# A change to a kernel

A Trainium2 kernel in Tile. Each change is traced through the code before it is run; then its result is given, and at the end why.

## The inputs

From the reference program:

~~~python
D_MODEL = 1024
BATCH = 1
SEQ = 512
DEPTH = 2
GRID_W = 64
CTX_LEN = 256
MIX_WIDTH = D_MODEL
RET_WIDTH = MIX_WIDTH // 2
POOL_WIDTH = MIX_WIDTH - RET_WIDTH
RET_HEADS = 4
RET_HEAD_DIM = RET_WIDTH // RET_HEADS
RET_CHUNK = 128
POOL_WINDOWS = (2, 4, 8, 16)
POOL_GROUPS = len(POOL_WINDOWS)
POOL_GROUP_DIM = POOL_WIDTH // POOL_GROUPS
IN_PROJ_WIDTH = 4 * RET_WIDTH + POOL_WIDTH
IN_PROJ_SPLITS = (RET_WIDTH, 2 * RET_WIDTH, 3 * RET_WIDTH, 4 * RET_WIDTH)
N_GROUPS = 4
EXPERTS_PER_GROUP = 8
N_EXPERTS = N_GROUPS * EXPERTS_PER_GROUP
TOP_K = 2
EXPERT_FF = D_MODEL // 2
MOE_BLOCK = 128
ROPE_BASE = 10000.0
NORM_EPS = 1e-6
kernel_name = "hybrid_retention_pool_hmoe_dit"
_drawn_inputs = setup_inputs
def setup_inputs(seed: int = 0) -> dict:
    key = jax.random.key(seed)
    ks = jax.random.split(key, 24)
    f32 = jnp.float32
    def nrm(k, shape, scale):
        return jax.random.normal(k, shape, f32) * scale
    gamma0 = 1.0 - 2.0 ** (-5.0 - np.arange(RET_HEADS, dtype=np.float32))
    logit0 = jnp.asarray(np.log(gamma0 / (1.0 - gamma0)), f32)
    return {
        "x": nrm(ks[0], (BATCH, SEQ, D_MODEL), 1.0),
        "c": nrm(ks[1], (BATCH, D_MODEL), 1.0),
        "ctx": nrm(ks[2], (BATCH, CTX_LEN, D_MODEL), 1.0),
        "c_ctx": nrm(ks[3], (D_MODEL,), 1.0),
        "ada_w": nrm(ks[4], (DEPTH, D_MODEL, 6 * D_MODEL), 0.5 * D_MODEL ** -0.5),
        "ada_b": nrm(ks[5], (DEPTH, 6 * D_MODEL), 0.02),
        "norm1_g": 1.0 + nrm(ks[6], (DEPTH, D_MODEL), 0.1),
        "w_in": nrm(ks[7], (DEPTH, D_MODEL, IN_PROJ_WIDTH), D_MODEL ** -0.5),
        "decay_fwd": logit0[None, :] + nrm(ks[8], (DEPTH, RET_HEADS), 0.05),
        "decay_bwd": logit0[None, :] + nrm(ks[9], (DEPTH, RET_HEADS), 0.05),
        "pool_w": nrm(ks[10], (DEPTH, POOL_GROUPS, POOL_GROUP_DIM, POOL_GROUP_DIM), POOL_GROUP_DIM ** -0.5),
        "pool_scale": 1.0 + nrm(ks[11], (DEPTH, POOL_WIDTH), 0.1),
        "w_out": nrm(ks[12], (DEPTH, MIX_WIDTH, D_MODEL), MIX_WIDTH ** -0.5),
        "norm2_g": 1.0 + nrm(ks[13], (DEPTH, D_MODEL), 0.1),
        "router_g_w": nrm(ks[14], (DEPTH, D_MODEL, N_GROUPS), D_MODEL ** -0.5),
        "router_g_b": nrm(ks[15], (DEPTH, N_GROUPS), 0.01),
        "router_e_w": nrm(ks[16], (DEPTH, D_MODEL, N_EXPERTS), D_MODEL ** -0.5),
        "router_e_b": nrm(ks[17], (DEPTH, N_EXPERTS), 0.01),
        "exp_w_gate": nrm(ks[18], (DEPTH, N_EXPERTS, D_MODEL, EXPERT_FF), D_MODEL ** -0.5),
        "exp_w_up": nrm(ks[19], (DEPTH, N_EXPERTS, D_MODEL, EXPERT_FF), D_MODEL ** -0.5),
        "exp_w_down": nrm(ks[20], (DEPTH, N_EXPERTS, EXPERT_FF, D_MODEL), EXPERT_FF ** -0.5),
        "final_norm_g": 1.0 + nrm(ks[21], (D_MODEL,), 0.1),
    }
def setup_inputs(seed=0):
    import zlib
    import numpy as np
    out = dict(_drawn_inputs(seed))
    spreads = {}
    factors = {'router_g_b': 32.017, 'router_e_b': 6.64}
    for name, (base, spread) in spreads.items():
        noise = np.random.default_rng([zlib.crc32(name.encode()), seed]).standard_normal(out[name].shape)
        drawn = base * np.exp(spread * noise) if base else spread * noise
        out[name] = __import__('jax').numpy.asarray(drawn.astype(out[name].dtype))
    for name, factor in factors.items():
        out[name] = (out[name] * factor).astype(out[name].dtype)
    return out
~~~

## The kernel

This version passes the check below. Parts that the changes do not touch are left out, as marked.

~~~python
import math
from contextlib import ExitStack
import concourse.bass as bass
import concourse.tile as tile
from concourse import mybir
from concourse._compat import with_exitstack
F32 = mybir.dt.float32
F16 = mybir.dt.float16
BF16 = mybir.dt.bfloat16
I32 = mybir.dt.int32
U32 = mybir.dt.uint32
AF = mybir.ActivationFunctionType
ALU = mybir.AluOpType
AX = mybir.AxisListType
ET = mybir.EngineType
D = 1024
NLAT = 512
NCTX = 256
DEPTH = 2
H = 4
KC = 8
NE = 32
FF = 512
CAP = 96
WS = 64.0
IWS = 1.0 / WS
VS = 1024.0
EPS = 1e-6
KSC = 128.0 ** -0.5
WINS = (2, 4, 8, 16)
NG = 14
NR = 7
CF0 = 522
ADA_PE = [0, 1, 2, 3, 4, 4, 6, 6, 8, 8, 10, 12, 12, 14, 16, 18]
ADA_DVE = [5, 7, 9, 11, 13, 15, 17, 18]
@with_exitstack
def kernel_body(ctx: ExitStack, tc: tile.TileContext, a: dict, out: bass.AP):
    nc = tc.nc
    pc = ctx.enter_context(tc.tile_pool(name="const", bufs=1))
    pg = ctx.enter_context(tc.tile_pool(name="g", bufs=NG))
    prw = ctx.enter_context(tc.tile_pool(name="r", bufs=NR))
    pw = ctx.enter_context(tc.tile_pool(name="w", bufs=10))
    ps_ = ctx.enter_context(tc.tile_pool(name="s", bufs=6))
    pp = ctx.enter_context(tc.tile_pool(name="p", bufs=8, space=bass.MemoryType.PSUM))
    pd = ctx.enter_context(tc.tile_pool(name="d", bufs=1, space=bass.MemoryType.DRAM))
    ctx.enter_context(tc.manual_schedule())
    def G(shape, dt, name):
        return pg.tile(shape, dt, name=name, tag="G")
    def R(shape, dt, name):
        return prw.tile(shape, dt, name=name, tag="R")
    def W(shape, dt, name="wt"):
        return pw.tile(shape, dt, name=name, tag="W")
    def S(shape, dt=F32, name="st"):
        return ps_.tile(shape, dt, name=name, tag="S")
    def P(shape, name="pt"):
        return pp.tile(shape, F32, name=name, tag="P")
    V, A, Q, T = nc.vector, nc.scalar, nc.gpsimd, nc.tensor
    modr = [pd.tile([6, 2, D], F32, name=f"modr{l}") for l in range(DEPTH)]
    xs = [pd.tile([6 * 128, D], F32, name=f"xs{l}") for l in range(DEPTH)]
    hs = [pd.tile([(6 - 2 * l) * 128, 2 * D], F16, name=f"hs{l}") for l in range(DEPTH)]
    items = []
    def ada_item(l, s, c):
        if s == 0:
            return ("ada", l, s, c), a["ada0"][l, c], [128, 4, 512]
        return ("ada", l, s, c), a["ada_w"][l, :, 2048:4096].rearrange("(p c) f -> p c f", c=KC)[:, c, :], [128, 2048]
    def mod_item(l, sec, q):
        return ("mod", l, sec, q), a["ada_w"][l, :, sec * D:(sec + 1) * D].rearrange(
            "(p c) f -> p c f", c=KC)[:, 2 * q:2 * q + 2, :], [128, 2, D]
    def win_item(l, g, hf):
        return ("win", l, g, hf), a["w_in"][l, g, hf * 512:(hf + 1) * 512, :].rearrange(
            "(c p) f -> p c f", p=128), [128, 4, 512]
    def wout_item(l, n, hf):
        return ("wout", l, n, hf), a["w_out"][l, hf * 512:(hf + 1) * 512, n * 512:(n + 1) * 512].rearrange(
            "(c p) f -> p c f", p=128), [128, 4, 512]
    def exp_item(l, e, m, hf):
        if m < 2:
            src = a[("exp_w_gate", "exp_w_up")[m]][l, e, hf * 512:(hf + 1) * 512, :].rearrange(
                "(p c) f -> p c f", c=4)
            return ("exp", l, e, m, hf), src, [128, 4, 512]
        src = a["exp_w_down"][l, e, hf * 256:(hf + 1) * 256, :].rearrange("(c p) f -> p c f", p=128)
        return ("exp", l, e, m, hf), src, [128, 2, 1024]
    MATS = [4, 0, 1, 2, 3]
# ... lines 83 to 112 left out
    def pump():
        while st["nl"] < len(items) and st["nl"] - st["ng"] < st["depth"]:
            key, src, shape = items[st["nl"]]
            t = R(shape, F32, "raw")
            nc.sync.dma_start(out=t, in_=src)
            raws[key] = t
            st["nl"] += 1
    def get(*key):
        assert items[st["ng"]][0] == key, (items[st["ng"]][0], key)
        if key not in raws:
            st["depth"] = max(st["depth"], 1)
            pump()
        t = raws.pop(key)
        st["ng"] += 1
        return t
    cf = pc.tile([128, a["cf"].shape[1]], F32, name="cf")
    cvt = pc.tile([128, 80], F32, name="cv")
# ... lines 130 to 132 left out
    sel = pc.tile([128, KC, 32], F32, name="sel")
    x_src = a["x"][0]
    c_src = a["ctx"][0]
    def x_tile_src(i):
        return x_src[i * 128:(i + 1) * 128, :] if i < 4 else c_src[(i - 4) * 128:(i - 3) * 128, :]
# ... lines 138 to 147 left out
    def cslice(n):
        nonlocal o_
        r = cf[:, o_:o_ + n]
        o_ += n
        return r
# ... lines 153 to 163 left out
    sinT = cslice(512)
    assert o_ == a["cf"].shape[1]
    par = pc.tile([128, a["par"].shape[1]], F32, name="par")
    rw = par[:, 0:2 * KC * 36].rearrange("p (l c n) -> p l c n", l=2, c=KC)
# ... lines 168 to 171 left out
    ones_c = pc.tile([128, 1], F32, name="ones_c")
    V.memset(ones_c, 1.0 / 128.0)
    mhalf = pc.tile([128, 8], F32, name="mhalf")
    V.memset(mhalf, -0.5)
    ones32 = pc.tile([128, 32], F32, name="ones32")
    V.memset(ones32, 1.0)
    ones16 = pc.tile([128, 128], F16, name="ones16")
    V.memset(ones16, 1.0)
    tri16 = pc.tile([128, 128], F16, name="tri16")
    ident16 = pc.tile([128, 128], F16, name="ident16")
    zero16 = pc.tile([1, 128], F16, name="zero16")
    V.memset(zero16, 0.0)
    dpos = pc.tile([128, 128], F32, name="dpos")
    dneg = pc.tile([128, 128], F32, name="dneg")
    lg = pc.tile([128, 16], F32, name="lg")
    nlg = pc.tile([128, 16], F32, name="nlg")
    lg128 = pc.tile([128, 16], F32, name="lg128")
    cdec = pc.tile([128, 16], F32, name="cdec")
    kdec = pc.tile([128, 16], F32, name="kdec")
    def decay_tables():
        lgx = pc.tile([128, 4, 16], F32, name="lgx")
        u, z, z2, acc = (lgx[:, i, :] for i in range(4))
        V.tensor_scalar(u, dec, -1.0, None, op0=ALU.mult)
        V.tensor_tensor(u, u, dec, op=ALU.max)
        A.activation(u, u, AF.Exp, scale=-1.0)
        V.tensor_scalar(z, u, 2.0, None, op0=ALU.add)
        V.reciprocal(z, z)
        V.tensor_tensor(z, z, u, op=ALU.mult)
        V.tensor_tensor(z2, z, z, op=ALU.mult)
# ... lines 201 to 206 left out
        V.tensor_tensor(acc, acc, z, op=ALU.mult)
        V.tensor_scalar(lg, dec, 0.0, None, op0=ALU.min)
        V.scalar_tensor_tensor(lg, acc, -2.0, lg, op0=ALU.mult, op1=ALU.add)
        V.tensor_scalar(nlg, lg, -1.0, None, op0=ALU.mult)
        V.tensor_scalar(lg128, lg, 128.0, None, op0=ALU.mult)
# ... lines 212 to 215 left out
    abT = [pc.tile([128, 16, 2], F32, name=f"abT{l}") for l in range(DEPTH)]
# ... lines 217 to 240 left out
        V.tensor_tensor(bt, pt, bt, op=ALU.add)
# ... lines 242 to 247 left out
    def expert_order(bt, lo, hi):
        bp = W([128, 512], F32, "adap")
        V.tensor_copy(bp[lo:hi].rearrange("q (c p) -> q p c", c=4), bt[lo:hi].rearrange("q (p c) -> q p c", c=4))
        return bp
# ... lines 252 to 313 left out
    def ada_columns():
        while ada_late:
            l, q, bt = ada_late.pop(0)
            tp = P([128, 2, 2, 2], "abp")
            for m in range(4):
                T.matmul(tp[:, m // 2, m % 2, :], lhsT=bt[:, m * 128:(m + 1) * 128], rhs=colsel, start=True, stop=True)
            o = abT[l].rearrange("p (s q m) v -> p s q m v", s=2, q=4)[:, :, q]
            ad = adac[:, l].rearrange("p k (q m) -> p k q m", q=4)
            for sec in range(2):
                V.tensor_tensor(o[:, sec], tp[:, sec], ad[:, sec, q].unsqueeze(2).to_broadcast([128, 2, 2]), op=ALU.add)
            V.scalar_tensor_tensor(o[:, 1], o[:, 1], 1.0, ad[:, 2, q].unsqueeze(2).to_broadcast([128, 2, 2]),
                                   op0=ALU.add, op1=ALU.mult)
    def mod_rows(l, sec, nv=2, tmp_=True):
        t = (R if tmp_ else G)([128, nv, D], F32, "modrow")
        nc.scalar.dma_start(out=t, in_=modr[l][sec, 0:nv].unsqueeze(0).to_broadcast([128, nv, D]))
        return t
    rwa = pc.tile([128, 2, KC, 36], F32, name="rwa")
    rba = pc.tile([128, 2, 36], F32, name="rba")
    def rms(xin, eng=None):
        sq = W([128, D], BF16, "sqj")
        ss = S([128, 1], F32, "ss")
        A.activation(sq, xin, AF.Square, accum_out=ss)
        (eng or V).tensor_scalar(ss, ss, 1.0 / D, EPS, op0=ALU.mult, op1=ALU.add)
        Q.tensor_tensor(ss, ss, mhalf[:, 0:1], op=ALU.pow)
        return ss
    def conv_half(t, hi, lo):
        A.activation(hi, t, AF.Copy, scale=WS)
        V.scalar_tensor_tensor(lo, t, WS, hi, op0=ALU.mult, op1=ALU.subtract)
    convs = {}
    def conv_w(kind, l, g, hf):
        if hf == 0:
            convs[kind, l, g] = (G([128, KC, 512], F16, "whi"), G([128, KC, 512], F16, "wlo"))
        hi, lo = convs[kind, l, g]
        t = get(kind, l, g, hf)
        conv_half(t, hi[:, 4 * hf:4 * hf + 4, :], lo[:, 4 * hf:4 * hf + 4, :])
        pump()
    def mm3(o, lh, ll, rh, rl, first, last):
        T.matmul(o, lhsT=lh, rhs=rh, start=first, stop=False)
        T.matmul(o, lhsT=lh, rhs=rl, start=False, stop=False)
        T.matmul(o, lhsT=ll, rhs=rh, start=False, stop=last)
    def split(hi, lo, src, eng=None):
        A.activation(hi, src, AF.Copy)
        (eng or V).tensor_tensor(lo, src, hi, op=ALU.subtract)
    SEGS = ((0, 0, 4), (1, 4, 2))
    def x_transpose(xtiles, v, chunks, dst):
        nt = SEGS[v][2]
        pts = [P([128, 512], "xT") for _ in chunks]
        for i in range(nt):
            for pt, c in zip(pts, chunks):
                T.transpose(pt[:, i * 128:(i + 1) * 128],
                            xtiles[i // 2][:, i % 2, c * 128:(c + 1) * 128], ident)
        for pt, c in zip(pts, chunks):
            A.copy(dst[c // 4][:, c % 4, :nt * 128] if v == 0 else dst[0][:, c, :], pt[:, :nt * 128])
    def alloc_hT():
        return (G([128, KC, 512], F16, "hTh"), G([128, KC, 512], F16, "hTl"), G([128, 2, KC, 256], F16, "hTc"))
    mod_pend = []
    def mod_flush(keep=0):
        while len(mod_pend) > keep:
            lo, tmp, hi, eng = mod_pend.pop(0)
            eng.tensor_tensor(lo, tmp, hi, op=ALU.subtract)
# ... lines 374 to 390 left out
    def x_transpose_mod(l, xtiles, hT, v, chunks=range(KC)):
        nt = SEGS[v][2]
        gs_ = 4 if v == 0 else 2
        for c0 in chunks[::gs_]:
            pts = [P([128, 512], "xT") for _ in range(gs_)]
            for i in range(nt):
                for c in range(c0, c0 + gs_):
                    T.transpose(pts[c - c0][:, i * 128:(i + 1) * 128],
                                xtiles[i // 2][:, i % 2, c * 128:(c + 1) * 128], ident)
            for c in range(c0, c0 + gs_):
                modulate(l, hT, pts[c - c0][:, :nt * 128], v, c, False)
        mod_flush()
    def norm_in_place(xtiles, eng=None):
        late = None
        for i in range(2 * len(xtiles)):
            xx = xtiles[i // 2][:, i % 2, :]
            ss = rms(xx, eng)
            if late:
                (eng or V).tensor_scalar(late[0], late[0], late[1], None, op0=ALU.mult)
            late = xx, ss
        (eng or V).tensor_scalar(late[0], late[0], late[1], None, op0=ALU.mult)
# ... lines 412 to 425 left out
    def pool_lat(hT, wt, pls, chunks, groups=range(4)):
        hi, lo = wt
        for c in chunks:
            for g in groups:
                sl = slice(g * 128, (g + 1) * 128)
                mm3(pls[g], hi[:, c, sl], lo[:, c, sl], hT[0][:, c, :], hT[1][:, c, :], c == 0, c == KC - 1)
# ... lines 432 to 445 left out
    def rope_out(pl, pcx, dst, sc):
        if pl is not None:
            sw = W([128, 512], F32, "sw")
            for b in range(4):
                A.activation(sw[32 * (b ^ 1):32 * (b ^ 1) + 32, :], pl[32 * b:32 * b + 32, :], AF.Copy, scale=sc)
            V.scalar_tensor_tensor(dst[:, 0:512], pl, sc, cosT, op0=ALU.mult, op1=ALU.mult)
            Q.tensor_tensor(sw, sw, sinT, op=ALU.mult)
            Q.tensor_tensor(dst[:, 0:512], dst[:, 0:512], sw, op=ALU.add)
        if pcx is not None:
            A.activation(dst[:, 512:768], pcx, AF.Copy, scale=sc)
    def mix_dst(mix, ch, t0, n):
        mh, ml, mc = mix
        if t0 == 0:
            return mh[:, ch, :], ml[:, ch, :]
        return mc[:, 0, ch, :], mc[:, 1, ch, :]
    def r3(x):
        return x.rearrange("p (t d) -> p t d", d=128)
    def ret_tables(l, h):
        kf, kb = l * 8 + h, l * 8 + 4 + h
        t = W([128, 3, 128], F32, "dtb")
        dm, qf, qb = t[:, 0], t[:, 1], t[:, 2]
        V.tensor_scalar(dm, dpos, lg[:, kf:kf + 1], None, op0=ALU.mult)
        V.scalar_tensor_tensor(dm, dneg, lg[:, kb:kb + 1], dm, op0=ALU.mult, op1=ALU.add)
        A.activation(dm, dm, AF.Exp)
        A.activation(qf, iot, AF.Exp, scale=lg[:, kf:kf + 1], bias=lg[:, kf:kf + 1])
        A.activation(qb, iot, AF.Exp, scale=nlg[:, kb:kb + 1], bias=lg128[:, kb:kb + 1])
        V.tensor_tensor(dm, dm, ident, op=ALU.add)
        return t
    def ret_k(job):
        l, h, kt = job["l"], job["h"], job["kt"]
        kf, kb = l * 8 + h, l * 8 + 4 + h
        rt1 = job["rt1"] = R([128, 2, 768], F32, "kfb")
        for t0, nt in ((0, 4), (4, 2)):
            pk = P([128, 512], "pk")
            for i in range(nt):
                T.transpose(pk[:, i * 128:(i + 1) * 128], kt[:, (t0 + i) * 128:(t0 + i + 1) * 128], ident)
            sl, n = slice(t0 * 128, (t0 + nt) * 128), nt * 128
            A.activation(rt1[:, 0, sl], pk[:, :n], AF.Copy, scale=kdec[:, kf:kf + 1])
            V.tensor_scalar(rt1[:, 1, sl], pk[:, :n], kdec[:, kb:kb + 1], None, op0=ALU.mult)
# ... lines 485 to 519 left out
    def ret_o(job):
        vt, gt, rt1, sg_ = job["vt"], job["gt"], job["rt1"], job["st"]
        job["sq"], job["og"] = [], []
        for (t0, nt), sw in zip(job["segs"], job["sw"]):
            po = P([128, 512], "po")
            for i in range(nt):
# ... lines 526 to 531 left out
                o = po[:, i * 128:(i + 1) * 128]
                T.matmul(o, lhsT=vt[:, t, :], rhs=sw[:, i, :], start=True, stop=False)
                for q, (d, k_) in enumerate(terms):
                    T.matmul(o, lhsT=sg_[:, k_, :], rhs=rt1[:, d, sl], start=False, stop=(q == len(terms) - 1))
            n = nt * 128
            sq = W([128, 512], F32, "osq")
# ... lines 538 to 542 left out
    def ret_mean(job):
        job["rs"] = []
        pm = P([128, 512], "pm")
        for (t0, nt), sq in zip(job["segs"], job["sq"]):
            for i in range(nt):
                T.matmul(pm[:, t0 + i:t0 + i + 1], lhsT=sq[:, i * 128:(i + 1) * 128], rhs=ones_c,
                         start=True, stop=True)
        nt = sum(n for _, n in job["segs"])
        rs = S([128, 6], F32, "rs4")
        V.tensor_scalar(rs[:, :nt], pm[:, :nt], EPS, None, op0=ALU.add)
        Q.tensor_tensor(rs[:, :nt], rs[:, :nt], mhalf[:, :nt], op=ALU.pow)
        job["rs"] = rs
    def ret_out(job):
        rs = job["rs"]
        for (t0, nt), og in zip(job["segs"], job["og"]):
            pr = P([128, 512], "prs")
            for i in range(nt):
                T.transpose(pr[:, i * 128:(i + 1) * 128], rs[:, t0 + i:t0 + i + 1].to_broadcast([128, 128]), ident)
            n = nt * 128
            V.tensor_tensor(og[:, :n], pr[:, :n], og[:, :n], op=ALU.mult)
            hi, lo = mix_dst(job["mix"], job["h"], t0 * 128, n)
            split(hi, lo, og[:, :n], Q)
# ... lines 565 to 577 left out
        for o, n, src, _ in streams:
# ... lines 579 to 589 left out
        for o, n, _, t0 in streams:
# ... lines 591 to 598 left out
    def pool_mm(pf, mix, pwt):
        l, g, cur, streams = pf
        for o, n, _, t0 in streams:
            pq = P([128, 512], "pq")
            T.matmul(pq[:, :n], lhsT=pwt[:, g, :], rhs=cur[:, o:o + n], start=True, stop=True)
            tmp = W([128, 512], F32, "pqs")
            V.tensor_scalar(tmp[:, :n], pq[:, :n], psc[:, l, g:g + 1], None, op0=ALU.mult)
            hi, lo = mix_dst(mix, 4 + g, t0, n)
            split(hi, lo, tmp[:, :n], Q)
    def mixer(l, hT, ctx_out, pls):
# ... lines 609 to 613 left out
        def sub_work():
            n = next(steps)
            mi, sub = divmod(n, 4)
            if sub < 2 and l <= mi < 4:
                conv_w("win", l, MATS[mi + 1], sub)
            if mi == 4 and sub >= 2:
                conv_w("wout", l, 0, sub - 2)
            mod_sums()
            for (kind, *q), *_ in ada_plan[l][n]:
                (mod_chunk if kind == "mod" else ada_chunk)(*q)
# ... lines 624 to 627 left out
        for g in range(4):
            if ctx_out:
                pcs[g] = proj_T(hT, wt, g, do_lat=False)[1]
            if g == 2:
                if ctx_out:
# ... lines 633 to 637 left out
        def pool_step(h, sub):
            if h == 0:
                if backs:
                    pool_mm(backs.pop(0), mix, pwt)
                k = sub + (3 if ctx_out else 2)
                if k < 4:
                    fronts[k](pcs[k])
# ... lines 645 to 683 left out
    def out_and_route(l, mix, job, nt):
        mh, ml, mc = mix
        nv = 2 if nt > 4 else 1
        wts = [convs.pop(("wout", l, 0))]
        rt = Route(l, nt)
        h2 = []
        rows = []
# ... lines 691 to 693 left out
        XS = {}
# ... lines 695 to 707 left out
        def load_x(j):
            xx = G([128, 2, D], F32, "xr")
            src = (x_src, c_src)[j // 2][(j % 2) * 256:(j % 2) * 256 + 256, :] if l == 0 else \
                xs[0][j * 256:(j + 1) * 256, :]
            nc.sync.dma_start(out=xx, in_=src.rearrange("(t p) d -> p t d", p=128))
            XS[j] = xx
        def resid(i, n, eng):
            v = 0 if i < 4 else 1
            pyt = pys.pop((i, n))[0]
            xx = XS[i // 2][:, i % 2, :]
            tmp = W([128, 512], F32, "ytmp")
            V.tensor_tensor(tmp, pyt, rows[0][:, v, n * 512:(n + 1) * 512], op=ALU.mult)
            eng.tensor_tensor(xx[:, n * 512:(n + 1) * 512], xx[:, n * 512:(n + 1) * 512], tmp, op=ALU.add)
# ... lines 721 to 748 left out
        def store_rows(i):
            nc.sync.dma_start(out=hs[l][i * 128:(i + 1) * 128, :].rearrange("p (r d) -> p r d", r=2),
                              in_=h2[i // 2][:, :, i % 2, :])
        def square(i):
            xx = XS[i // 2][:, i % 2, :]
            ssx[i] = rms(xx)
            nc.scalar.dma_start(out=xs[l][i * 128:(i + 1) * 128, :], in_=xx)
        def rt_tr(i, qs):
            for q in qs:
                pt = P([128, 4, 128], "h2p")
                for m in range(4):
                    c = 4 * q + m
                    T.transpose(pt[:, m, :], XS[i // 2][:, i % 2, c * 128:(c + 1) * 128], ident)
                hb = W([128, 512], F32, "h2T")
                A.copy(hb, pt.rearrange("p m n -> p (m n)"))
                hb_t[i, q] = hb
        def rt_mm(i, wait=False):
            v = 0 if i < 4 else 1
            pr = P([128, 512], "prl")
            for c in range(KC):
                T.matmul(pr[:, 0:36], lhsT=hb_t[i, c // 4][:, (c % 4) * 128:(c % 4 + 1) * 128], rhs=rwa[:, v, c, :],
                         start=(c == 0), stop=(c == KC - 1))
            prs[i] = pr
            if not wait:
                rt_logits(i)
        prs = {}
        def rt_logits(i):
            V.scalar_tensor_tensor(rt.L[:, i, 0:36], prs.pop(i)[:, 0:36], ssx[i], rba[:, 0 if i < 4 else 1, :],
                                   op0=ALU.mult, op1=ALU.add)
        rcol = []
        lows = []
        def router_load():
            t = W([128, 128], F32, "rcol")
            for s_ in range(2):
                for v in range(nv):
                    o = (s_ * nv + v) * KC
                    nc.scalar.dma_start(out=t[o:o + KC, :], in_=modr[l][1 + s_, v].rearrange("(c p) -> c p", p=128))
            rcol.append(t)
        def router_cols():
            n = 2 * nv * KC
            pt = P([128, 512], "rcp")
            T.transpose(pt[:, 0:n], rcol[0][0:n, :], ident[0:n, 0:n])
            ab = W([128, 2, nv, KC], F32, "rab")
            V.tensor_copy(ab.rearrange("p s v c -> p (s v c)"), pt[:, 0:n])
            rcol[0] = ab
        def router_prep():
            ab = rcol[0]
            pb = P([128, 512], "rcb")
            for v in range(nv):
                V.tensor_tensor(rwa[:, v], rw[:, l], ab[:, 1, v].unsqueeze(2).to_broadcast([128, KC, 36]), op=ALU.mult)
                for c in range(KC):
                    T.matmul(pb[:, v * 36:(v + 1) * 36], lhsT=ab[:, 0, v, c:c + 1].to_broadcast([128, 128]),
                             rhs=rw[:, l, c, :], start=(c == 0), stop=(c == KC - 1))
                V.tensor_tensor(rba[:, v], pb[:, v * 36:(v + 1) * 36], rb[:, l, :], op=ALU.add)
        def load_rows(v):
            if v == 0:
                rows.append(R([128, nv, D], F32, "modrow"))
                nc.scalar.dma_start(out=rows[0], in_=modr[l][0, 0:nv].unsqueeze(0).to_broadcast([128, nv, D]))
            t = R([128, 2, D], F32, "modrow")
            (nc.sync if v else nc.scalar).dma_start(out=t, in_=modr[l][4:6, v].unsqueeze(0).to_broadcast([128, 2, D]))
            rows.append(t)
# ... lines 810 to 812 left out
        load_x(0)
        y_mm(0, 0, heads, False)
        y_mm(1, 0, heads, False)
        ret_o(job)
        y_mm(0, 0, pools, False)
        ret_mean(job)
        mod_sums()
        ada_columns()
        conv_w("wout", l, 1, 0)
        y_mm(1, 0, pools, False)
        router_cols()
        conv_w("wout", l, 1, 1)
        load_x(1)
        wts.append(convs.pop(("wout", l, 1)))
        ret_out(job)
        y_mm(0, 1, heads + pools, False)
        st["depth"] = NR - 2
        conv_e(l, 0, 0, 0)
        router_prep()
        for i in range(nt):
            lastt = i == nt - 1
            parts = [([], [3]) if (i, n) in pys else (range(4), range(4, KC)) for n in range(2)]
            y_mm(i, 0, parts[0][0], False)
            if i > 1 and lastt:
                rt_tr(i - 1, (0, 1))
                new_conv(l, 0, 2)
                lows.append(conv_hi(l, 0, 2, 0))
                norm2(i - 1, False)
            y_mm(i, 0, parts[0][1], True)
            resid(i, 0, V if lastt else Q)
            if lastt:
                conv_lo(lows.pop())
            if i > 1 and not lastt:
                rt_tr(i - 1, (0, 1))
                norm2(i - 1, False)
                if i == 4:
                    load_rows(1)
            y_mm(i, 1, parts[1][0], False)
            if i == 1:
                rt_tr(0, (0, 1))
                norm2(0, False)
            elif i:
                rt_mm(i - 1, lastt)
                if not lastt:
                    rt.choose(i - 1)
            if lastt:
                y_mm(i, 1, (4, 5), False)
                rt_tr(i, (0,))
                y_mm(i, 1, (6, 7), True)
            else:
                y_mm(i, 1, parts[1][1], True)
            if i == 1:
                rt_mm(0)
                rt.choose(0)
            if i > 1:
                store_rows(i - 2)
            resid(i, 1, V)
            if lastt:
                rt_tr(i, (1,))
                rt_logits(i - 1)
                rt.choose(i - 1)
                break
            square(i)
# ... lines 876 to 886 left out
        rt_mm(i, True)
        rt.positions(0, i)
        rt_logits(i)
        pe = W([128, nt, CAP], F16, "pe")
        rt.choose(i, [lambda j=j: make_sel(pe, rt.posm[:, :, 0:1], (j,), V) for j in range(i)])
        g0 = gather_first(h2, pe, nt, range(2))
        low = norm2(i, True)
        rt.positions(i, nt)
        make_sel(pe, rt.posm[:, :, 0:1], (i,), V)
        low()
        store_rows(i)
        g0 += gather_first(h2, pe, nt, range(2, 4))
        conv_lo(lows.pop())
        return h2, rt, (pe, g0)
    class Route:
        def __init__(self, l, nt):
            self.nt = nt
            self.tmp = G([128, nt, 232], F32, "rtmp")
            self.L = self.tmp[:, :, 0:40]
            V.memset(self.L[:, :, 36:40], -1e30)
            self.ix = W([128, nt, 16], U32, "rix")
            self.oh = W([128, nt, 32], F16, "roh")
            self.v4 = pc.tile([128, nt, 32, 4], F16, name=f"rv{l}", tag="rv")
            self.posm = pc.tile([128, nt, 32], F32, name=f"rp{l}", tag="rp")
            self.ov = pc.tile([128, 6, 32], F32, name=f"ov{l}", tag="ov")
            self.si = pc.tile([128, 32], I32, name=f"si{l}", tag="si")
            self.sv = pc.tile([128, 2, 32], F32, name=f"sv{l}", tag="sv")
            self.novi = pc.tile([1, 1], I32, name=f"nov{l}")
        def choose(self, i, between=()):
            t, L, ix = self.tmp[:, i], self.L[:, i], self.ix[:, i]
            g8, e8, em, pen, o1 = t[:, 40:48], t[:, 48:56], t[:, 56:88], t[:, 88:120], t[:, 120:152]
            gf, ef = t[:, 216:217], t[:, 217:219]
            between = list(between)
            def gap():
                if between:
                    between.pop(0)()
            V.max(g8, L[:, 32:40])
            gap()
            V.max_index(ix[:, 0:8], g8, L[:, 32:40])
            gap()
            V.tensor_copy(gf, ix[:, 0:1])
            gap()
            V.tensor_scalar(pen, iotg, gf, -1e30, op0=ALU.not_equal, op1=ALU.mult)
            gap()
            V.tensor_tensor(em, L[:, 0:32], pen, op=ALU.add)
            gap()
            V.max(e8, em)
            gap()
            V.max_index(ix[:, 8:16], e8, em)
            V.tensor_copy(ef, ix[:, 8:10])
            V.tensor_scalar(o1, iot32, ef[:, 0:1], None, op0=ALU.is_equal)
            V.scalar_tensor_tensor(self.oh[:, i], iot32, ef[:, 1:2], o1, op0=ALU.is_equal, op1=ALU.add)
        def positions(self, i0, i1):
            nt, oh = i1 - i0, self.oh
            pos = P([128, 512], "pos")[:, 0:nt * 32].rearrange("p (t e) -> p t e", e=32)
            for i in range(i0, i1):
                for j in range(i + 1):
                    T.matmul(pos[:, i - i0, :], lhsT=(tri16 if j == i else ones16), rhs=oh[:, j, :],
                             start=(j == 0), stop=(j == i))
            V.scalar_tensor_tensor(self.posm[:, i0:i1], pos, 1.0, oh[:, i0:i1], op0=ALU.add, op1=ALU.mult)
        def slots(self):
# ... lines 948 to 965 left out
            V.tensor_scalar(dead, t, 0.5, 8192.0, op0=ALU.is_lt, op1=ALU.mult)
            V.scalar_tensor_tensor(self.si[0:CAP], t, -1.0, dead, op0=ALU.add, op1=ALU.add)
            if nt > 4:
                V.tensor_scalar(self.sv[0:CAP, 1], t, NLAT + 0.5, None, op0=ALU.is_gt)
        def table(self, rs, n):
            nt = self.nt
            pt = P([128, 512], "ptab")[0:CAP, 0:n]
            for k in range(2):
                for i in range(nt):
                    T.matmul(pt, lhsT=self.ph[k][:, i, :], rhs=rs[k][:, i],
                             start=(k == i == 0), stop=(k == 1 and i == nt - 1))
            return pt
        def values(self):
            nt, tmp, oh, v4 = self.nt, self.tmp, self.oh, self.v4
            g0, o1, o2, tv = tmp[:, :, 56:60], tmp[:, :, 120:152], tmp[:, :, 152:184], tmp[:, :, 184:216]
            gs, w1, w2, ex = (tmp[:, :, 220 + i] for i in range(4))
            def bc(x, n=32):
                return x.unsqueeze(2).to_broadcast([128, nt, n])
# ... lines 984 to 987 left out
            V.tensor_tensor(v4[:, :, :, 0], oh, bc(tokv[:, 0:nt]), op=ALU.mult)
            V.tensor_reduce(gs, g0, axis=AX.X, op=ALU.add)
            V.tensor_scalar(w1, ex, 1.0, None, op0=ALU.add)
            V.reciprocal(gs, gs)
            V.reciprocal(w1, w1)
            V.tensor_tensor(w1, w1, gs, op=ALU.mult)
            V.tensor_tensor(w2, w1, ex, op=ALU.mult)
            rs = []
# ... lines 996 to 1030 left out
    def make_sel(dst, posb, tiles, eng=None):
        for i in tiles:
            (eng or Q).tensor_scalar(dst[:, i, :], iot1, posb[:, i, :], None, op0=ALU.is_equal)
    def gather_mm(h2, pe, nt, tiles, pts):
        for k, pt in pts:
            q, r = divmod(k, 2)
            for m in range(4):
                c = 4 * q + m
                for i in tiles:
                    T.matmul(pt[:, m, :], lhsT=h2[i // 2][:, r, i % 2, c * 128:(c + 1) * 128],
                             rhs=pe[:, i, :], start=False, stop=(i == nt - 1 and m == 3))
    def gather_first(h2, pe, nt, ks):
        pts = [(k, P([128, 4, CAP], "pgx")) for k in ks]
        for _, pt in pts:
            T.matmul(pt.rearrange("p m n -> p (m n)"), lhsT=zero16,
                     rhs=ident16[0:1].unsqueeze(1).to_broadcast([1, 3, 128]), start=True, stop=False)
        gather_mm(h2, pe, nt, range(nt - 1), pts)
        return pts
    def gather_last(h2, pe, nt, pts):
        gather_mm(h2, pe, nt, (nt - 1,), pts)
        xh = W([128, KC, CAP], F16, "xh")
        xl = W([128, KC, CAP], F16, "xl")
        for k, pt in pts:
            A.copy((xl if k % 2 else xh)[:, 4 * (k // 2):4 * (k // 2) + 4, :], pt)
        return xh, xl
    def fetch(l, xg, si):
        Q.indirect_dma_start(
            out=xg[0:CAP], out_offset=None, in_=hs[l],
            in_offset=bass.IndirectOffsetOnAxis(ap=si, axis=0), bounds_check=(6 - 2 * l) * 128 - 1,
            oob_is_err=False)
    def turn(xg):
        out = []
        for r in range(2):
            pt = pp.tile([128, KC, CAP], F16, name="pgx", tag="P")
            for c in range(KC):
                o = r * D + c * 128
                T.transpose(pt[:, c, :], xg[0:CAP, o:o + 128], ident16[0:CAP, 0:CAP])
            out.append(pt)
        return out
    def turned(pts):
        xh = W([128, KC, CAP], F16, "xh")
        xl = W([128, KC, CAP], F16, "xl")
        V.tensor_copy(xh, pts[0])
        A.copy(xl, pts[1])
        return xh, xl
    def slot_vals(pe, v4e, nt):
        pv = P([128, 512], "psv")
        for i in range(nt):
            T.matmul(pv[0:CAP, 0:4], lhsT=pe[:, i, :], rhs=v4e(i), start=(i == 0), stop=(i == nt - 1))
        sv = S([128, 8], F32, "sv")
        si = S([128, 1], I32, "si")
        V.tensor_copy(sv[0:CAP, 0:1], pv[0:CAP, 0:1])
        V.tensor_reduce(sv[0:CAP, 1:2], pv[0:CAP, 1:4], axis=AX.X, op=ALU.add)
        V.tensor_scalar(sv[0:CAP, 1:2], sv[0:CAP, 1:2], IWS / VS, None, op0=ALU.mult)
        V.tensor_scalar(sv[0:CAP, 2:3], sv[0:CAP, 0:1], 0.5, 8192.0, op0=ALU.is_lt, op1=ALU.mult)
        V.scalar_tensor_tensor(si[0:CAP], sv[0:CAP, 0:1], -1.0, sv[0:CAP, 2:3], op0=ALU.add, op1=ALU.add)
        V.tensor_scalar(sv[0:CAP, 3:4], sv[0:CAP, 0:1], NLAT + 0.5, None, op0=ALU.is_gt)
        return sv, si
    def gate_up(w, xe, out_ps):
        hi, lo = w
        xh, xl = xe
        for f in range(4):
            sl = slice(f * 128, (f + 1) * 128)
            for c in range(KC):
                mm3(out_ps[:, f, :], hi[:, c, sl], lo[:, c, sl], xh[:, c, :], xl[:, c, :], c == 0, c == KC - 1)
    def act_gate(pg_):
        sg = W([128, 4, CAP], F32, "sg")
        A.activation(sg, pg_, AF.Silu, scale=IWS)
        return sg
    def act_mult(pu, sg):
        V.scalar_tensor_tensor(sg[:, 0:2], pu[:, 0:2], IWS, sg[:, 0:2], op0=ALU.mult, op1=ALU.mult)
        V.tensor_tensor(sg[:, 2:4], pu[:, 2:4], sg[:, 2:4], op=ALU.mult)
    def act_split(sg):
        at = W([128, 2, 2, CAP], F16, "at")
        A.copy(at[:, 0], sg[:, 0:2])
        V.tensor_tensor(at[:, 1], sg[:, 0:2], at[:, 0], op=ALU.subtract)
        return at
    def down_mm(w, raw, at, sg, n):
        hi, lo = w
        sl = slice(n * 512, (n + 1) * 512)
        pt = P([128, 512], "pdn")
        for f in range(2):
            mm3(pt[0:CAP, :], at[:, 0, f, :], at[:, 1, f, :], hi[:, f, sl], lo[:, f, sl], f == 0, False)
        for f in range(2, 4):
            T.matmul(pt[0:CAP, :], lhsT=sg[:, f, :], rhs=raw[:, f - 2, sl], start=False, stop=(f == 3))
        return pt
    def down_out(pt, wcol, yt, n):
        A.activation(yt[0:CAP, n * 512:(n + 1) * 512], pt[0:CAP, :], AF.Copy, scale=wcol)
    def gate_rows(yg, ctx, g2r, nv):
        if nv == 1:
            return [g2r[0:CAP, 0, n * 512:(n + 1) * 512] for n in range(2)]
        gn = yg[0:CAP, 1, :]
        Q.tensor_scalar(gn, g2r[0:CAP, 1, :], ctx, None, op0=ALU.mult)
        Q.tensor_tensor(gn, gn, g2r[0:CAP, 0, :], op=ALU.add)
        return [gn[:, n * 512:(n + 1) * 512] for n in range(2)]
    def scatter(l, yg, si, gs, eng):
        yt = yg[:, 0, :]
        for n in range(2):
            yn = yt[0:CAP, n * 512:(n + 1) * 512]
            eng.tensor_tensor(yn, yn, gs[n], op=ALU.mult)
        scatter_rows(l, yg, si)
    def scatter_rows(l, yg, si):
        Q.indirect_dma_start(
            out=xs[l], out_offset=bass.IndirectOffsetOnAxis(ap=si, axis=0),
            in_=yg[0:CAP, 0, :], in_offset=None, bounds_check=6 * 128 - 1, oob_is_err=False,
            compute_op=ALU.add)
    natives = {}
    def new_conv(l, e, m):
        if m == 2:
            t = G([128, 2, 2, 1024], F16, "wd")
            convs[l, e, m] = (t[:, 0], t[:, 1])
            return
        convs[l, e, m] = (G([128, KC, 512], F16, "whi"), G([128, KC, 512], F16, "wlo"))
    def conv_e(l, e, m, hf):
        if hf == 0:
            new_conv(l, e, m)
        hi, lo = convs[l, e, m]
        t = get("exp", l, e, m, hf)
        k_ = 4 if m < 2 else 2
        conv_half(t, hi[:, k_ * hf:k_ * hf + k_, :], lo[:, k_ * hf:k_ * hf + k_, :])
        pump()
    def conv_hi(l, e, m, hf):
        k_ = 4 if m < 2 else 2
        sl = slice(k_ * hf, k_ * hf + k_)
        hi, lo = convs[l, e, m]
        t = get("exp", l, e, m, hf)
        A.activation(hi[:, sl, :], t, AF.Copy, scale=WS)
        return lo[:, sl, :], t, hi[:, sl, :]
    def conv_lo(low):
        lo, t, hi = low
        V.scalar_tensor_tensor(lo, t, WS, hi, op0=ALU.mult, op1=ALU.subtract)
        pump()
    def moe(l, h2, rt, pe0, nt, post_load=None):
        nv = 2 if nt > 4 else 1
        posm, v4 = rt.posm, rt.v4
        def overflow_blocks():
            _, vals = nc.values_load_multi_w_load_instructions(
                rt.novi[0:1, 0:1], engines=mybir.ALL_ENGINES, min_val=0, max_val=16)
            nov = vals[0]
            bc = pc.tile([128, 6], F32, name=f"bc{l}")
            eix = pc.tile([1, 1], I32, name=f"eix{l}")
            V.memset(bc[:, 0:1], -1.0)
            with tc.If(nov > 0):
                with tc.For_i(0, nov) as _i:
                    V.tensor_scalar(bc[:, 0:1], bc[:, 0:1], 1.0, None, op0=ALU.add)
                    cmp, eq = rt.ov[:, 3], rt.ov[:, 4]
                    V.tensor_scalar(cmp, rt.cum, bc[:, 0:1], None, op0=ALU.is_le)
                    V.tensor_reduce(bc[:, 1:2], cmp, axis=AX.X, op=ALU.add)
                    V.tensor_tensor(cmp, cmp, rt.nb, op=ALU.mult)
                    V.tensor_reduce(bc[:, 2:3], cmp, axis=AX.X, op=ALU.add)
                    V.tensor_tensor(bc[:, 3:4], bc[:, 0:1], bc[:, 2:3], op=ALU.subtract)
                    V.tensor_scalar(bc[:, 3:4], bc[:, 3:4], 1.0, float(CAP), op0=ALU.add, op1=ALU.mult)
                    V.tensor_scalar(eq, iot32, bc[:, 1:2], None, op0=ALU.is_equal)
                    V.tensor_copy(eix, bc[0:1, 1:2])
                    _, ev = nc.values_load_multi_w_load_instructions(
                        eix[0:1, 0:1], engines=[ET.SP], min_val=0, max_val=NE - 1)
                    ev = ev[0]
                    eqb = eq.unsqueeze(1).to_broadcast([128, nt, 32])
                    wt = W([128, 512], F32, "pm2")
                    pm = wt[:, 0:nt * 32].rearrange("p (t e) -> p t e", e=32)
                    pb, vf = wt[:, 256:256 + nt].unsqueeze(2), wt[:, 264:264 + nt]
                    V.tensor_tensor(pm, posm, eqb, op=ALU.mult)
                    V.tensor_reduce(pb[:, :, 0], pm, axis=AX.X, op=ALU.add)
                    V.tensor_scalar(pb[:, :, 0], pb[:, :, 0], bc[:, 3:4], None, op0=ALU.subtract)
                    vb = W([128, nt, 4], F16, "vb2")
                    for q in range(4):
                        V.tensor_tensor(pm, v4[:, :, :, q], eqb, op=ALU.mult)
                        V.tensor_reduce(vf, pm, axis=AX.X, op=ALU.add)
                        V.tensor_copy(vb[:, :, q], vf)
                    pe = W([128, nt, CAP], F16, "pe")
                    make_sel(pe, pb, range(nt))
                    sv, si = slot_vals(pe, lambda i: vb[:, i, :], nt)
                    fetch(l, xg[:, 0], si[0:CAP, :1])
                    xe = turned(turn(xg[:, 0]))
                    rawb = R([128, 2048], F32, "raw")
                    wb = [G([128, 4096], F16, n) for n in ("whi", "wlo")]
                    def weights(m):
                        hi, lo = (w.rearrange("p (c n) -> p c n", c=KC if m < 2 else 4) for w in wb)
                        nm = ("exp_w_gate", "exp_w_up", "exp_w_down")[m]
                        rr, k_ = (512, 4) if m < 2 else (256, 2)
                        for hf in range(2):
                            raw = rawb.rearrange("p (c n) -> p c n", c=k_)
                            nc.sync.dma_start(out=raw, in_=a[nm][l, bass.ds(ev, 1), hf * rr:(hf + 1) * rr, :].rearrange(
                                "a (p c) f -> p (a c) f" if m < 2 else "a (c p) f -> p (a c) f", p=128))
                            conv_half(raw, hi[:, k_ * hf:k_ * hf + k_, :], lo[:, k_ * hf:k_ * hf + k_, :])
                        return hi, lo
                    pgt = P([128, 4, CAP], "pgate")
                    gate_up(weights(0), xe, pgt)
                    sg = act_gate(pgt)
                    put = P([128, 4, CAP], "pup")
                    gate_up(weights(1), xe, put)
                    act_mult(put, sg)
                    V.tensor_scalar(sg[:, 2:4], sg[:, 2:4], IWS, None, op0=ALU.mult)
                    at = W([128, 2, 4, CAP], F16, "atf")
                    split(at[:, 0], at[:, 1], sg)
                    hi, lo = weights(2)
                    yg = G([128, 2, D], F32, "ye")
                    gs = gate_rows(yg, sv[0:CAP, 3:4], g2r, nv)
                    for n in range(2):
                        pt = P([128, 512], "pdn")
                        sl = slice(n * 512, (n + 1) * 512)
                        for f in range(4):
                            mm3(pt[0:CAP, :], at[:, 0, f, :], at[:, 1, f, :], hi[:, f, sl], lo[:, f, sl], f == 0, f == 3)
                        down_out(pt, sv[0:CAP, 1:2], yg[:, 0, :], n)
                    scatter(l, yg, si[0:CAP, :1], gs, V)
                load_latent(nc.gpsimd)
        xl = []
        def load_latent(eng=nc.sync):
            for i in range(4):
                eng.dma_start(out=xl[i // 2][:, i % 2, :], in_=xs[l][i * 128:(i + 1) * 128, :])
        def sel_transposed(pe):
            pt = P([128, 512], "pst")
            for i in range(4):
                T.matmul(pt[0:CAP, i * 128:(i + 1) * 128], lhsT=pe[:, i, :], rhs=ident16, start=True, stop=True)
            t = W([128, 512], F16, "selT")
            A.copy(t[0:CAP], pt[0:CAP])
            return t
        def last_down(w, raw, at, sg, yg, e, gs):
            yh = G([128, 2, D], F16, "yh")
            for n in range(2):
                sl = slice(n * 512, (n + 1) * 512)
                pt = down_mm(w, raw, at, sg, n)
                yn = yg[0:CAP, 0, sl]
                V.scalar_tensor_tensor(yn, pt[0:CAP, :], rt.sv[0:CAP, 0, e:e + 1], gs[n], op0=ALU.mult, op1=ALU.mult)
                A.activation(yh[0:CAP, 0, sl], yn, AF.Copy)
                (V if n else Q).tensor_tensor(yh[0:CAP, 1, sl], yn, yh[0:CAP, 0, sl], op=ALU.subtract)
            return yh
        def add_last(selT, yh):
            for i in range(4):
                for n in range(2):
                    sl = slice(n * 512, (n + 1) * 512)
                    pt = P([128, 512], "pcm")
                    for r in range(2):
                        T.matmul(pt, lhsT=selT[0:CAP, i * 128:(i + 1) * 128], rhs=yh[0:CAP, r, sl],
                                 start=(r == 0), stop=(r == 1))
                    xx = xl[i // 2][:, i % 2, sl]
                    V.tensor_tensor(xx, pt, xx, op=ALU.add)
        st["depth"] = NR
        lows = []
        def hi_(e, m, hf):
            if hf == 0:
                new_conv(l, e, m)
            lows.append(conv_hi(l, e, m, hf))
        def lo_():
            conv_lo(lows.pop(0))
        def native(e):
            natives[l, e] = get("exp", l, e, 2, 1)
        def weight(e):
            return rt.sv[0:CAP, 0, e:e + 1]
        def slot(e):
            return rt.si[0:CAP, e:e + 1]
        def rows_of(e):
            yg = G([128, 2, D], F32, "ye")
            return yg, gate_rows(yg, rt.sv[0:CAP, 1, e:e + 1], g2r, nv)
        xg = G([128, 2, 2 * D], F16, "xg")
        Q.memset(xg[0:CAP].bitcast(F32), 0.0)
        pe, g0 = pe0
        xe = gather_last(h2, pe, nt, g0)
        pgt = P([128, 4, CAP], "pgate")
        gate_up(convs.pop((l, 0, 0)), xe, pgt)
        rt.slots()
        for e in (1, 2):
            fetch(l, xg[:, e % 2], slot(e))
        hi_(1, 0, 1)
        sg = act_gate(pgt)
        g2r = mod_rows(l, 3, nv, False)
        if nv == 2:
            Q.tensor_tensor(g2r[:, 1, :], g2r[:, 1, :], g2r[:, 0, :], op=ALU.subtract)
        put = P([128, 4, CAP], "pup")
        gate_up(convs.pop((l, 0, 1)), xe, put)
        lo_()
        hi_(1, 1, 0)
        act_mult(put, sg)
        at = act_split(sg)
        lo_()
        rt.values()
        hi_(1, 1, 1)
        yg, gs = rows_of(0)
        w, raw = convs.pop((l, 0, 2)), natives.pop((l, 0))
        xt_ = turn(xg[:, 1])
        for n in range(2):
            pt = down_mm(w, raw, at, sg, n)
            if n == 0:
                xe = turned(xt_)
            down_out(pt, weight(0), yg[:, 0, :], n)
        lo_()
        scatter(l, yg, slot(0), gs, Q)
        pgt = P([128, 4, CAP], "pgate")
        gate_up(convs.pop((l, 1, 0)), xe, pgt)
# ... lines 1320 to 1322 left out
        hi_(2, 0, 1)
        xt_ = turn(xg[:, 0])
        xn = turned(xt_)
        lo_()
# ... lines 1327 to 1334 left out
        for e in (3, 4):
            fetch(l, xg[:, e % 2], slot(e))
        xe = xn
        pes = None
        for e in range(1, NE):
# ... lines 1340 to 1345 left out
            w, raw = convs.pop((l, e, 2)), natives.pop((l, e))
            yg, gs = rows_of(e)
            if e == NE - 2:
                st["depth"] = NR - 2
# ... lines 1350 to 1364 left out
            pt = down_mm(w, raw, at, sgd, 0)
            down_out(pt, weight(e), yg[:, 0, :], 0)
            if nx2:
                hi_(e + 2, 1, 0)
            pt = down_mm(w, raw, at, sgd, 1)
            down_out(pt, weight(e), yg[:, 0, :], 1)
            scatter(l, yg, slot(e), gs, Q)
            if nx2:
                xn = turned(turn(xg[:, e % 2]))
                lo_()
                hi_(e + 2, 1, 1)
                if e + 4 < NE:
                    fetch(l, xg[:, e % 2], slot(e + 4))
            else:
                xl += [G([128, 2, D], F32, "xl") for _ in range(2)]
# ... lines 1380 to 1386 left out
            if e == 8:
                rt.overflow()
        overflow_blocks()
        if l == 0:
            st["depth"] = 4
            conv_w("win", 1, 4, 0)
            conv_w("win", 1, 4, 1)
        yh = last_down(w, raw, at, sgd, yg, NE - 1, gs)
        if l == 0:
            scatter_rows(l, yg, slot(NE - 1))
        add_last(selT, yh)
        return xl
    iot1 = pc.tile([128, CAP], F16, name="iot1")
# ... lines 1400 to 1405 left out
    V.tensor_scalar(tri16, dtab, 0.0, None, op0=ALU.is_gt)
    V.tensor_copy(ident16, ident)
    V.tensor_scalar(dpos, dtab, 0.0, None, op0=ALU.max)
# ... lines 1409 to 1412 left out
    def quarter(q):
        for c in (2 * q, 2 * q + 1):
            ada_chunk(0, 0, c)
    def columns(q):
        ada_columns()
        for c in (2 * q, 2 * q + 1):
            modulate(0, hT, xT[c // 4][:, c % 4, :], 0, c, True)
# ... lines 1420 to 1463 left out
    mix, job = mixer(0, hT, True, pls)
    h2, rt, pe0 = out_and_route(0, mix, job, 6)
    xt = moe(0, h2, rt, pe0, 6)
    xt.append(G([128, 2, D], F32, "x"))
    nc.sync.dma_start(out=xt[2], in_=xs[0][512:768, :].rearrange("(t p) d -> p t d", p=128))
# ... lines 1469 to 1479 left out
    st["depth"] = 4
    mix, job = mixer(1, hT, False, pls)
    h2, rt, pe0 = out_and_route(1, mix, job, 4)
    fg = []
    def load_fg():
        fg.append(G([128, D], F32, "fg"))
        nc.sync.dma_start(out=fg[0], in_=a["fng"].unsqueeze(0).to_broadcast([128, D]))
    xl = moe(1, h2, rt, pe0, 4, load_fg)
    late = None
    for i in range(5):
# ... lines 1490 to 1559 left out
def kernel(**inputs):
    import concourse.bacc as _bacc
    from concourse.bass_utils import run_bass_kernel_spmd as _run
    nc = _bacc.Bacc("TRN2", target_bir_lowering=False, num_devices=1)
    arrays, aps = {}, {}
    for name, arr in _arrays(inputs).items():
        arrays[f"in_{name}_dram"] = arr
        aps[name] = nc.dram_tensor(f"in_{name}_dram", arr.shape, mybir.dt.from_np(arr.dtype),
                                   kind="ExternalInput").ap()
    o = nc.dram_tensor("out_0_dram", (1, NLAT, D), F32, kind="ExternalOutput").ap()
# ... lines 1570 to 1574 left out
~~~

## The check

Each version is built for the chip and then run in the instruction-level simulator with its race detector on. The run must end, and the outputs must be finite and agree with the reference within bounds. A version can fail by a data race, a semaphore race, a deadlock, NaN or inf, wrong values, a read of memory that it has not written, or a refusal by the build. The simulator fills memory that was never written with NaN and refuses most reads of bytes that still belong to an earlier tile. Tile gives a tile its slot at its first write; tiles of one tag take their slots in the order in which the code first writes them, while other ready work may be reordered; a deadlock over slots is found when the kernel is built. The race detector takes semaphore waits and drains, with what follows from them, as order. Queue order serves between TensorE's matmuls and transposes, except in the row-tile case below; on another engine it does not order a compute instruction's write after an earlier compute instruction's read, whatever the distance. It also counts as data races, when nothing orders them, two engines on one PSUM bank and 32-partition quadrant, reads included; two matmuls from different row tiles of one tiling mode into one bank and quadrant; and two Pool instructions in which different Q7 cores both read or both write the same 16 partitions, the cores being counted from each operand's start partition. A wait on an engine's compute instruction covers its earlier compute instructions. Most reads of SBUF or PSUM bytes last written under another tensor's name are refused, padding included.

## Change 1, to the kernel above

~~~diff
--- before.py
+++ after.py
@@ -911,6 +911,7 @@
             self.ov = pc.tile([128, 6, 32], F32, name=f"ov{l}", tag="ov")
             self.si = pc.tile([128, 32], I32, name=f"si{l}", tag="si")
             self.sv = pc.tile([128, 2, 32], F32, name=f"sv{l}", tag="sv")
+            V.memset(self.si[CAP:128], 8192)
             self.novi = pc.tile([1, 1], I32, name=f"nov{l}")
         def choose(self, i, between=()):
             t, L, ix = self.tmp[:, i], self.L[:, i], self.ix[:, i]
@@ -1055,7 +1056,7 @@
         return xh, xl
     def fetch(l, xg, si):
         Q.indirect_dma_start(
-            out=xg[0:CAP], out_offset=None, in_=hs[l],
+            out=xg, out_offset=None, in_=hs[l],
             in_offset=bass.IndirectOffsetOnAxis(ap=si, axis=0), bounds_check=(6 - 2 * l) * 128 - 1,
             oob_is_err=False)
     def turn(xg):
@@ -1079,6 +1080,7 @@
             T.matmul(pv[0:CAP, 0:4], lhsT=pe[:, i, :], rhs=v4e(i), start=(i == 0), stop=(i == nt - 1))
         sv = S([128, 8], F32, "sv")
         si = S([128, 1], I32, "si")
+        V.memset(si[CAP:128], 8192)
         V.tensor_copy(sv[0:CAP, 0:1], pv[0:CAP, 0:1])
         V.tensor_reduce(sv[0:CAP, 1:2], pv[0:CAP, 1:4], axis=AX.X, op=ALU.add)
         V.tensor_scalar(sv[0:CAP, 1:2], sv[0:CAP, 1:2], IWS / VS, None, op0=ALU.mult)
@@ -1132,7 +1134,7 @@
     def scatter_rows(l, yg, si):
         Q.indirect_dma_start(
             out=xs[l], out_offset=bass.IndirectOffsetOnAxis(ap=si, axis=0),
-            in_=yg[0:CAP, 0, :], in_offset=None, bounds_check=6 * 128 - 1, oob_is_err=False,
+            in_=yg[0:si.shape[0], 0, :], in_offset=None, bounds_check=6 * 128 - 1, oob_is_err=False,
             compute_op=ALU.add)
     natives = {}
     def new_conv(l, e, m):
@@ -1200,7 +1202,7 @@
                     pe = W([128, nt, CAP], F16, "pe")
                     make_sel(pe, pb, range(nt))
                     sv, si = slot_vals(pe, lambda i: vb[:, i, :], nt)
-                    fetch(l, xg[:, 0], si[0:CAP, :1])
+                    fetch(l, xg[:, 0], si[:, :1])
                     xe = turned(turn(xg[:, 0]))
                     rawb = R([128, 2048], F32, "raw")
                     wb = [G([128, 4096], F16, n) for n in ("whi", "wlo")]
@@ -1278,12 +1280,15 @@
         def weight(e):
             return rt.sv[0:CAP, 0, e:e + 1]
         def slot(e):
-            return rt.si[0:CAP, e:e + 1]
+            return rt.si[:, e:e + 1]
+        yes = [G([128, 2, D], F32, "ye") for _ in range(2)]
+        for t in yes:
+            Q.memset(t[CAP:128, 0], 0.0)
         def rows_of(e):
-            yg = G([128, 2, D], F32, "ye")
+            yg = yes[e % 2]
             return yg, gate_rows(yg, rt.sv[0:CAP, 1, e:e + 1], g2r, nv)
         xg = G([128, 2, 2 * D], F16, "xg")
-        Q.memset(xg[0:CAP].bitcast(F32), 0.0)
+        Q.memset(xg.bitcast(F32), 0.0)
         pe, g0 = pe0
         xe = gather_last(h2, pe, nt, g0)
         pgt = P([128, 4, CAP], "pgate")
~~~

### Trace

1. The hunks, in order.
- `Route.__init__`: a DVE memset of `self.si[CAP:128]` (I32, partitions 96 to 127) to 8192; const tag "si", one slot shared by both layers.
- `fetch`: destination `xg[0:CAP]` becomes `xg`, 128 rows.
- `slot_vals`: a DVE memset of `si[CAP:128]`, tag "S".
- `scatter_rows`: source `yg[0:si.shape[0], 0, :]`, 128 or 96 rows.
- Overflow block: `fetch` gets `si[:, :1]`.
- `moe`: `slot(e)` becomes 128 rows; two lasting G tiles `yes`, each with a Pool memset of `t[CAP:128, 0]`; `rows_of` picks `yes[e % 2]`; the `xg` memset on Pool covers all 128 partitions.

2. Route's memset: who writes the 128 index rows, and is the shared slot safe? `V.scalar_tensor_tensor(self.si[0:CAP], ...)` writes rows 0 to 95; the new memset writes 96 to 127 in all 32 columns. So `rt.si[:, e:e+1]` is fully written under its own name. For l=1 the memset is the first write of `si1` in the slot of `si0`. The last readers of `si0` are layer 0's scatters, all earlier in the code, so the release comes from earlier work and cannot form a cycle. A DVE write starting at partition 96 of a 4-byte tile is aligned. `slots` is partly left out; its last printed lines write only `[0:CAP]`.

3. `fetch`: do the 32 extra rows touch anything? The bound is `(6 - 2*l)*128 - 1`, 767 or 511, and 8192 exceeds both, with `oob_is_err=False`. The existing dead rows already carry -1 + 8192 = 8191 or similar through the same test. Skipped rows leave `xg` alone, and `turn` reads only `xg[0:CAP, o:o+128]`. Index and destination both have 128 rows. Closed by the bound.

4. `slot_vals` and the overflow call: `si` has rows 96 to 127 from the memset and 0 to 95 from `scalar_tensor_tensor`, both before `fetch(l, xg[:, 0], si[:, :1])`. The block's scatter passes `si[0:CAP, :1]`, so `si.shape[0]` is 96 and its fresh `ye` tile, unwritten above row 95, is read only in rows 0 to 95. Consistent.

5. `scatter_rows` with `slot(e)`: 128 rows of `yg[:, 0, :]`. Rows 0 to 95 come from `down_out` and the multiply by `gs[n]`, for expert 31 from `last_down`; rows 96 to 127 from the memset `t[CAP:128, 0]`, in the same tile and under the same name. Indices 8192 exceed 767 and add nothing to `xs[l]`. For e=0 and e=2 the tile is `yes[0]`: expert 2's `down_out` overwrites rows that expert 0's DMA reads, a tracked write after read. The rows above 95 are never rewritten, so they stay zero through e=31. No NaN is read.

6. G slots: does holding two `ye` tiles exhaust the 14? At the `xg` memset for nt=6 the printed lines show: `h2` 3, `rtmp` 1, `(0,0)` 2, `(0,1)` 2, `(0,2)` 1, `(1,0)` 2 (its first half must precede `hi_(1, 0, 1)`), making 11; `yes` 2 gives 13, `xg` gives 14. It fits. `XS` and the mix tiles end with work earlier in the code. `g2r` comes after `gather_last` has read `h2` and after `(0,0)` is consumed, so slots free up without needing anything later.
A middle trip, at `hi_(e + 2, 1, 0)`: `wd(e)` 1, `(e+1,1)` 2, `(e+1,2)` 1, `(e+2,0)` 2, `(e+2,1)` 2 makes 8, plus `xg`, `g2r` and `yes` 2 is 12. At the tail, in the overflow block: `wd(31)` 1, `xg`, `g2r`, `yes` 2, `xl` 2, then `whi`, `wlo`, `ye` 3, which is at most 10, and at most 11 with layer 1's `fg`. Lines inside the loop are left out, but nothing printed exceeds 14.

7. The added Pool memsets and their neighbours. Order on the Pool queue:
`Q.memset(t[CAP:128, 0], 0.0)` for `yes[0]`, the same for `yes[1]`, then `Q.memset(xg.bitcast(F32), 0.0)`.
Which core serves which partitions? The check counts cores from each operand's start partition. For the first two the operand starts at 96, so core 0 writes 96 to 111 and core 1 writes 112 to 127. Both use the same assignment, so that pair is clean. For `xg` the operand starts at 0: core 6 writes 96 to 111 and core 7 writes 112 to 127. Different cores therefore write the same two groups of 16 partitions in neighbouring instructions.

8. Is the clash only about equal bytes? The tiles differ, so no byte is shared. The check's rule speaks of cores that "both read or both write the same 16 partitions", and names reads as well. Two reads never conflict over bytes, so the rule is about partition groups, as the PSUM rule is about bank and quadrant. Different tiles do not excuse the pair.

9. Does anything order the pair? The Trainium skill's GPSIMD page says that consecutive Pool instructions are not a barrier between Q7 cores: a core starts instruction N+1 when its share of N is done. Cores 6 and 7 can thus enter the `xg` memset while cores 0 and 1 still write `yes[1]`. A wait could come from a dependency. The `xg` memset depends on its slot's former tile, whose readers were issued before these memsets and cannot follow them. The first reader of the zero rows in `yes` is expert 0's scatter, far later. So nothing printed makes Pool wait for the completion of either `yes` memset before `xg` starts.

10. Was this already present in the kernel? The printed Pool compute operands all start at partition 0, among them `ss`, `sw`, `rs`, `dst`, and `yg[0:CAP, 1, :]` in `gate_rows`. There core k always serves group k. The old `xg[0:CAP]` memset too started at 0. The two new memsets are the first printed Pool operands starting at 96. The earlier side also matters: 128-row Pool writes such as the pow in `rms` put cores 6 and 7 on the same groups before the first `yes` memset. Waits on slot releases may cover those, so that side stays only possible.

11. Weighing. Indices, bounds, zero rows and slot counts close (steps 2 to 6). The finding is steps 7 to 9: in layer 0, ahead of the experts, the `xg` memset and the `yes` memsets write partitions 96 to 127 from different Q7 cores with no wait between them. It holds on any schedule that keeps the printed Pool order, and it comes before any wrong value could appear. What remains uncertain is whether the builder adds a wait for such a pair by itself. The forecast is a data race on Pool.

Verdict before the run: it fails with a data race (chance of passing: 30 in 100).

### Result

The version passed the check. It also gave the right result on a Trainium2 chip.

## Why change 1 passed

A near version read memory that it had not written, or went out of bounds:

~~~text
RuntimeError: Attempt to read data for sbuf tensor ye_3963 (id: 311) accessed memory that's potentially conflicting with
  - h2_1_3154 (line 48, id: 252)
~~~

From that version to this one:

~~~diff
--- before.py
+++ after.py
@@ -1135,5 +1135,5 @@
         Q.indirect_dma_start(
             out=xs[l], out_offset=bass.IndirectOffsetOnAxis(ap=si, axis=0),
-            in_=yg[:, 0, :], in_offset=None, bounds_check=6 * 128 - 1, oob_is_err=False,
+            in_=yg[0:si.shape[0], 0, :], in_offset=None, bounds_check=6 * 128 - 1, oob_is_err=False,
             compute_op=ALU.add)
     natives = {}
@@ -1235,5 +1235,5 @@
                             mm3(pt[0:CAP, :], at[:, 0, f, :], at[:, 1, f, :], hi[:, f, sl], lo[:, f, sl], f == 0, f == 3)
                         down_out(pt, sv[0:CAP, 1:2], yg[:, 0, :], n)
-                    scatter(l, yg, si[:, :1], gs, V)
+                    scatter(l, yg, si[0:CAP, :1], gs, V)
                 load_latent(nc.gpsimd)
         xl = []
@@ -1282,6 +1282,9 @@
         def slot(e):
             return rt.si[:, e:e + 1]
+        yes = [G([128, 2, D], F32, "ye") for _ in range(2)]
+        for t in yes:
+            Q.memset(t[CAP:128, 0], 0.0)
         def rows_of(e):
-            yg = G([128, 2, D], F32, "ye")
+            yg = yes[e % 2]
             return yg, gate_rows(yg, rt.sv[0:CAP, 1, e:e + 1], g2r, nv)
         xg = G([128, 2, 2 * D], F16, "xg")
~~~

The weak place is the scatter's new source. `slot(e)` now returns 128 index rows, so `yg[0:si.shape[0], 0, :]` reads rows 96 to 127, which neither `down_out` nor the multiply in `scatter` writes (both stop at `CAP`, 96).

The rule is the check's: most reads of bytes last written under another tile's name are refused. The near version took a fresh `G([128, 2, D], F32, "ye")` per expert and wrote only rows 0 to 95. The message names `ye_3963` against `h2_1_3154`, so the slot still held bytes of that earlier `h2` tile. The reader is a call of `scatter_rows`, the only printed line that reads a `ye` tile above row 95; the message does not say which call. The kernel before the change read `yg[0:CAP, 0, :]` only.

Here `Q.memset(t[CAP:128, 0], 0.0)` writes those rows in two lasting tiles. `yg = yes[e % 2]` keeps the name, and later experts rewrite only rows 0 to 95. The overflow block still takes a fresh `ye`, so `si[0:CAP, :1]` with `si.shape[0]` limits its read to 96 rows.

The index 8192 exceeds 767 and 511, so the extra rows are skipped. On a chip the near version's stale rows would likely have been skipped too; not run.

The trace in hindsight. Steps 3, 4 and 5 closed the real risks, including the exact rows on which the near version failed. The forecast went wrong in step 9. The core count in step 7 stands: cores 0 and 1 for a start at 96, cores 6 and 7 for `Q.memset(xg.bitcast(F32), 0.0)`.

Step 8 stands too: the check counts 16-partition groups, so different tiles do not excuse the pair. Step 9 turned "nothing printed makes Pool wait" into no wait at all, which was not established. The Trainium skill's GPSIMD page describes stale bytes when a Pool instruction reads what another core wrote. The pair here writes disjoint bytes of live tiles, so no such stale read was in view, but the check's rule does not ask for one.

The run reports no race, so under the check's rule as stated something ordered the pair; the printed lines do not show what. Step 11's "holds on any schedule" claimed too much.

To carry over. When a DMA's row count grows past the rows that compute writes, check who writes the extra rows under that tile's name, and that every caller with a fresh tile that leaves them unwritten keeps the smaller count. Before a Pool core clash is made the verdict, count the cores from each operand's start partition and treat an unprinted wait as unknown.
